# A change to a kernel

A Trainium2 kernel in raw Bass. Each change is traced through the code before it is run; then its result is given, and at the end why.

## The inputs

From the reference program:

~~~python
D_MODEL = 2048
BATCH = 1
SEQ = 256
DEPTH = 2
DEC_BATCH = 8
DEC_SEQ = 8
PAST_LEN = 2048
PAGE_SIZE = 128
BRANCH = D_MODEL // 2
N_BRANCH = 3
A_HEADS = 16
A_KV_HEADS = 4
A_HEAD_DIM = BRANCH // A_HEADS
A_GROUP = A_HEADS // A_KV_HEADS
WINDOW = 128
ROPE_THETA = 10000.0
POOL_WINDOWS = (2, 4, 8, 16)
POOL_GROUPS = 4
POOL_GROUP_DIM = BRANCH // POOL_GROUPS
POOL_HIST = 15
C_HEADS = 4
C_KEY = BRANCH // 2
C_DK = C_KEY // C_HEADS
C_DV = BRANCH // C_HEADS
C_GATE_RANK = 16
C_GATE_TAU = 16.0
GLA_CHUNK = 64
EPS = 1e-6
SPLITS = (BRANCH, A_KV_HEADS * A_HEAD_DIM, A_KV_HEADS * A_HEAD_DIM, BRANCH,
          BRANCH, BRANCH,
          C_KEY, C_KEY, BRANCH, C_GATE_RANK, BRANCH,
          N_BRANCH * D_MODEL)
IN_COLS = sum(SPLITS)
kernel_name = 'hybrid_swa_pool_gla_gated_step'
_drawn_inputs = setup_inputs
def setup_inputs(seed: int = 0) -> dict:
    key = jax.random.key(seed)
    ks = jax.random.split(key, 20)
    f32 = jnp.float32
    nrm = lambda k, shape: jax.random.normal(k, shape, dtype=f32)
    return {
        'x_prompt': nrm(ks[0], (BATCH, SEQ, D_MODEL)),
        'x_sample': nrm(ks[1], (DEC_BATCH, DEC_SEQ, D_MODEL)),
        'cache_a_k': nrm(ks[2], (DEPTH, DEC_BATCH, WINDOW, A_KV_HEADS, A_HEAD_DIM)),
        'cache_a_v': nrm(ks[3], (DEPTH, DEC_BATCH, WINDOW, A_KV_HEADS, A_HEAD_DIM)),
        'state_pool': nrm(ks[4], (DEPTH, DEC_BATCH, POOL_HIST, BRANCH)),
        'state_gla': nrm(ks[5], (DEPTH, DEC_BATCH, C_HEADS, C_DK, C_DV)),
        'norm_g': 1.0 + 0.02 * nrm(ks[6], (DEPTH, D_MODEL)),
        'w_in': nrm(ks[7], (DEPTH, D_MODEL, IN_COLS)) * D_MODEL ** -0.5,
        'q_norm_g': 1.0 + 0.02 * nrm(ks[8], (DEPTH, A_HEAD_DIM)),
        'k_norm_g': 1.0 + 0.02 * nrm(ks[9], (DEPTH, A_HEAD_DIM)),
        'sinks': nrm(ks[10], (DEPTH, A_HEADS)),
        'w_pool': nrm(ks[11], (DEPTH, POOL_GROUPS, POOL_GROUP_DIM, POOL_GROUP_DIM)) * POOL_GROUP_DIM ** -0.5,
        'pool_scale': 1.0 + 0.02 * nrm(ks[12], (DEPTH, BRANCH)),
        'w_gate_lr': nrm(ks[13], (DEPTH, C_GATE_RANK, C_KEY)) * C_GATE_RANK ** -0.5,
        'b_gate': 0.1 * nrm(ks[14], (DEPTH, C_KEY)),
        'gla_norm_g': 1.0 + 0.02 * nrm(ks[15], (DEPTH, C_DV)),
        'w_branch': nrm(ks[16], (DEPTH, N_BRANCH, BRANCH, D_MODEL)) * BRANCH ** -0.5,
        'w_out': nrm(ks[17], (DEPTH, D_MODEL, D_MODEL)) * D_MODEL ** -0.5,
    }
def setup_inputs(seed=0):
    import zlib
    import numpy as np
    out = dict(_drawn_inputs(seed))
    spreads = {}
    factors = {'q_norm_g': 58.575, 'sinks': 32.271, 'pool_scale': 7.561, 'gla_norm_g': 6.427}
    for name, (base, spread) in spreads.items():
        noise = np.random.default_rng([zlib.crc32(name.encode()), seed]).standard_normal(out[name].shape)
        drawn = base * np.exp(spread * noise) if base else spread * noise
        out[name] = __import__('jax').numpy.asarray(drawn.astype(out[name].dtype))
    for name, factor in factors.items():
        out[name] = (out[name] * factor).astype(out[name].dtype)
    return out
~~~

## The kernel

This version passes the check below. Parts that the changes do not touch are left out, as marked.

~~~python
from contextlib import ExitStack
import concourse.bass as bass
from concourse import mybir
F32 = mybir.dt.float32
F32R = mybir.dt.float32r
BF16 = mybir.dt.bfloat16
U8 = mybir.dt.uint8
ALU = mybir.AluOpType
ACT = mybir.ActivationFunctionType
AX = mybir.AxisListType
P = 128
DEPTH = 2
D = 2048
BRANCH = 1024
SEQ = 256
NB = 8
TS = 8
SMP = NB * TS
TOK = SEQ + SMP
KT_D = D // P
WINDOW = 128
# ... lines 22 to 24 left out
GH = 4
DK = 128
DV = 256
RANK = 16
# ... lines 29 to 31 left out
LEVELS = [1, 2, 4, 8, 16, 32, 64]
G_CQ, G_CK, G_CV, G_U, G_BZ, G_K, G_V, G_Q, G_CZ, G_AZ = 0, 2, 4, 8, 12, 16, 17, 18, 22, 26
# ... lines 34 to 36 left out
PAIRS = D // 256
# ... lines 38 to 48 left out
    return g if g < LR_AT // 4 else g + 1
LR_GROUP = LR_AT // 4
C_COS, C_SIN, C_IDENT, C_BLOCK, C_KEEP, C_INVC, C_BSEL, C_END = 0, 320, 640, 768, 896, 1216, 1280, 1288
R_NG, R_QG, R_KG, R_SINK, R_SSINK, R_PS, R_BG, R_GG, R_END = 0, 16, 17, 18, 34, 35, 43, 47, 49
def side_steps():
# ... lines 54 to 66 stand in the diff
    put(45, "second_chunk", 0, (0, 1, 2, 3))
    for k in range(8):
        put(53 + 2 * k, "sample_gla", k, (0, 1, 3))
    for k in range(2):
        put(69 + 2 * k, "gla_norm", k, (0, 1))
    put(72, "k_norm", 0, (2, 3))
    put(75, "kv_turn", 0, (2, 3))
# ... lines 74 to 88 stand in the diff
BANKS = {(n, k): banks for b in STEPS for n, k, banks in STEPS[b]}
# ... lines 90 to 100 stand in the diff
    return per_layer * l + k // STATES + 1
def slot_banks(j):
    return BANKS[("scores", j)]
def trunk(nc, ins, outs):
    with ExitStack() as ctx:
# ... lines 106 to 138 left out
        ones = place("ones", [P, P])
# ... lines 140 to 142 left out
        ta = place("ta", [P, 2, TOK])
# ... lines 144 to 156 left out
        o_c = place("o_c", [P, 8, TOK], at=mix0)
# ... lines 158 to 160 left out
        lev_e = place("lev_e", [P, GH, TOK], at=mix0 + 24 * T1)
        lev_k = place("lev_k", [P, GH, TOK], at=mix0 + 28 * T1)
# ... lines 163 to 174 left out
        squares = place("squares", [P, 4, TOK], at=part_c)
        w_gate = place("w_gate", [P, GH * DK], at=part_c + 12288 + 6144)
        cq = place("cq", [P, GH, TOK], at=part_a)
        ck = place("ck", [P, GH, TOK], at=part_a + 4 * T1)
# ... lines 179 to 185 left out
        side = ctx.enter_context(nc.psum_tensor("side", [P, 4, 512], F32))
# ... lines 187 to 196 left out
        gate_sigmoid = sem("gate_sigmoid")
        gated_hi = sem("gated_hi")
        exps_done = sem("exps_done")
        level_exp = sem("level_exp")
        level_k = sem("level_k")
# ... lines 202 to 233 left out
            def mark(self, *key):
                marks[key] = (self.s, self.value())
        def col(l, c, lo=0, hi=P):
            return par[lo:hi, l, c:c + 1]
        def two(t):
            return t.unsqueeze(1).to_broadcast([t.shape[0], 2, t.shape[1]])
# ... lines 240 to 248 left out
            return 2 * (BEATS * l + beat + 1)
        def segs(t3, B):
            n = TOK if B <= 4 else SEQ
            return t3[:, :, 0:n].rearrange("p h (a b) -> p h a b", b=2 * B), n // (2 * B)
# ... lines 253 to 258 stand in the diff
            v = Counted(dve, vec_done)
            given = [0]
            def from_act():
                given[0] += 1
                dve.wait_ge(act_given, loop_given[0] + given[0])
            loop_given = [0]
            free = [0]
            def split_lo(Q, s0):
                for s in range(2):
                    i = (2 * s0 + s) % 4
                    dve.wait_ge(hi_ready, Q * 2 + (s + 1))
                    dve.tensor_tensor(w_lo[i][:, :], raw[s0 % 4][:, 512 * s:512 * s + 512],
                                      w_hi[i][:, :].bitcast(F32), ALU.subtract).then_inc(lo_ready, 1)
# ... lines 272 to 284 left out
            v(dve.memset(ones[:, :], 1.0))
# ... lines 286 to 289 left out
            def first_x(j):
                from_act()
# ... lines 292 to 304 left out
            def take(l, g):
                G = GROUPS * l + group_no(g)
                end = last_half(l, first_beat(g) + 3)
                r2 = two(rstd[:, :])
                if g < G_CK:
                    read_group(l, G, end, lambda ps: dve.scalar_tensor_tensor(
                        cq[:, 2 * g:2 * g + 2, :], ps, float(DK) ** -0.5, r2, ALU.mult, ALU.mult))
                elif g < G_CV:
                    i = 2 * (g - G_CK)
                    read_group(l, G, end, lambda ps: dve.tensor_tensor(ck[:, i:i + 2, :], ps, r2, ALU.mult))
                elif g < G_U:
                    i = 2 * (g - G_CV)
                    read_group(l, G, end, lambda ps: dve.tensor_tensor(o_c[:, i:i + 2, :], ps, r2, ALU.mult))
                elif g < G_BZ:
                    pool_pair(l, g - G_U, G, end)
                elif g in (G_K, G_V) or G_Q <= g < G_CZ:
                    dst = ta if g != G_V else tb
                    if g == G_Q:
                        dve.wait_ge(kv_out, 48 * l + 48)
                    read_group(l, G, end, lambda ps: dve.tensor_tensor(dst[:, :, :], ps, r2, ALU.mult))
                else:
                    gate_pair(l, g, G, end)
                marks[("taken", l, g)] = (main_free, G + 1)
                if g < G_U or G_K <= g < G_CZ:
                    settle_group(G)
            pool_src = [None]
            def pool_pair(l, gi, G, end):
# ... lines 332 to 337 left out
                for t in range(2):
# ... lines 339 to 341 left out
                    last = dve.tensor_tensor(out, ps[:, t, SEQ:TOK].rearrange("p (b t) -> p b t", t=TS),
# ... lines 343 to 345 left out
                last.then_inc(main_free, 1)
# ... lines 347 to 377 left out
            def gate_product(l, g):
                n, o, i = gated_parts(g)
                if g == G_AZ:
                    from_act()
                dve.wait_ge(gate_sigmoid, len(GATED) * l + GATED.index(g) + 1)
                tt(ta[:, :, :], ta[:, :, :], tc[:, :, :], ALU.mult)
                tt(ta[:, :, :], ta[:, :, :], o[:, i:i + 2, :], ALU.mult)
                v.mark("gated", l, g)
            def gate_low(l, g):
                n, o, i = gated_parts(g)
                dve.wait_ge(gated_hi, len(GATED) * l + GATED.index(g) + 1)
                v(dve.tensor_tensor(br_lo[n][:, i:i + 2, :], ta[:, :, :], br_hi[n][:, i:i + 2, :].bitcast(F32),
                                    ALU.subtract))
                v.settle()
                v.mark("branch", l, g)
            def log_decay(l):
                wait_step(l, "gate", 0)
                for h in range(GH):
                    v(dve.tensor_scalar(lev_q[:, h, :], side[:, h, 0:TOK], col(l, R_BG + h), None, ALU.add))
                v.settle()
                v.mark("gate_in", l, 0)
            def log_decay_sum(l):
# ... lines 400 to 402 left out
                stt(lev_q[:, :, :], lev_e[:, :, :], -1.0 / 16.0, lev_q[:, :, :], ALU.mult, ALU.add)
                for h in range(GH):
                    v(dve.tensor_tensor_scan(cb[:, h, :], keep, lev_q[:, h, :], 0.0, ALU.mult, ALU.add))
# ... lines 406 to 409 left out
                v.mark("decay", l, 0)
            def level_prep(l, k):
                B = LEVELS[k - 1]
                e4, n = segs(lev_e, B)
# ... lines 414 to 422 stand in the diff
                w = segs(lev_e, B)[1] * 2 * B
                dve.wait_ge(level_exp, 7 * l + k)
                v(dve.tensor_tensor(odd_blocks(lev_q, B, 0, w), odd_blocks(cq, B, 0, w), odd_blocks(lev_e, B, 0, w), ALU.mult))
                v.mark("level", l, k)
            def level_take(l, k):
                wait_step(l, "level", k)
                B = LEVELS[k - 1] if k else 0
                for c in range(3 if k <= 3 else 2):
                    rows, n = (P, P) if c < 2 else (SMP, SMP)
                    att = (att_p[:, c, :] if c < 2 else att_s[0:SMP, :]).rearrange("p (h t) -> p h t", h=GH)
                    mask = gmask[0:rows, k:k + 1, 0:n]
                    got = side[0:rows, c, 0:GH * (n // 2 if k else n)].rearrange("p (h t) -> p h t", h=GH)
                    if k:
                        att, mask = odd_blocks(att, B), odd_blocks(mask, B)
                        got = got.rearrange("p h (a b) -> p h a b", b=B)
                    mask = mask.to_broadcast([rows, GH] + list(att.shape[2:]))
                    if B == 1:
# ... lines 440 to 443 left out
            def carry_prep(l):
                wait_step(l, "level", 7)
                dve.wait_ge(level_k, 7 * l + 7)
                from_act()
                tt(lev_q[:, :, :], cq[:, :, :], lev_e[:, :, :], ALU.mult)
                for h in range(GH):
                    for lo, hi, n in ((0, SEQ, P), (SEQ, TOK, TS)):
                        b3 = cb[:, h, lo:hi].rearrange("p (a b) -> p a b", b=n)
                        v(dve.tensor_tensor(lev_e[:, h, lo:hi].rearrange("p (a b) -> p a b", b=n),
                                            b3[:, :, n - 1:n].to_broadcast([P, (hi - lo) // n, n]), b3, ALU.subtract))
                v.settle()
                v.mark("end_gap", l, 0)
                from_act()
# ... lines 457 to 513 left out
            def prompt_softmax(l, j):
                p, small = probs[j % 2], smalls[j % 2]
                b0, b1 = slot_banks(j)
                wait_step(l, "scores", j)
# ... lines 518 to 550 left out
            def sample_softmax(l, k):
                p, small = probs[k % 2], smalls[k % 2]
                b0, = BANKS[("sample_scores", k)]
                wait_step(l, "sample_scores", k)
# ... lines 555 to 570 left out
            def sample_probs(l, k):
# ... lines 572 to 574 left out
                tt(small[:, 16:18], small[:, 12:14], small[:, 20:22], ALU.add)
# ... lines 576 to 581 left out
            def vector_part(l, beat):
# ... lines 583 to 593 left out
                if beat == 3:
                    from_act()
                if beat == LR_AT + 1:
# ... lines 597 to 599 left out
                    dve.tensor_tensor(ta[:, 0, :], group_psum(GROUPS * l + LR_GROUP)[:, 0, :], rstd[:, :],
                                      ALU.mult).then_inc(main_free, 1)
                    marks[("lr", l, 0)] = (main_free, GROUPS * l + LR_GROUP + 1)
                if beat == 12:
                    log_decay_sum(l)
                for g in gated_at(beat, 2):
# ... lines 606 to 616 stand in the diff
                for k in range(8):
                    if k and beat == 18 + 2 * k:
                        level_scale(l, k)
# ... lines 620 to 626 stand in the diff
                for name, k, _ in STEPS.get(beat, ()):
                    if name == "gate":
                        log_decay(l)
                    elif name == "level":
                        level_take(l, k)
# ... lines 632 to 642 left out
                    elif name == "gla_norm":
                        gla_scale(l, k)
                    elif name in ("k_norm", "q_norm"):
                        rope_pair(l, name, k)
                    elif name == "scores":
# ... lines 648 to 653 stand in the diff
                if beat == 34:
                    carry_prep(l)
# ... lines 656 to 661 stand in the diff
                b = 0
                for jj in range(2):
                    for n in range(3):
                        for part in range(6):
                            split_lo(i * 36 + (Q0 + b + 2), Q0 + b + 2)
                            b += 1
                            if part == 3:
                                dve.wait_ge(half_used, i * 72 + 2 * (Q0 + b))
                                dve.tensor_tensor(ta[:, :, :], group_psum(G0), two(rstd[:, :]),
                                                  ALU.mult).then_inc(main_free, 1)
                        dve.wait_ge(half_used, i * 72 + 2 * (Q0 + b))
                        from_act()
                        dst = tc if n == 0 else ta
# ... lines 675 to 678 left out
                        if n:
                            tt(tc[:, :, :], tc[:, :, :], ta[:, :, :], ALU.add)
# ... lines 681 to 685 left out
                    v(dve.tensor_tensor(lo, tc[:, :, :], hi.bitcast(F32), ALU.subtract))
            def out_body(l, i, py, last_layer):
                Q0 = BEATS * l + IN_BEATS + MIX_BEATS
                G0 = GROUPS * l + 1 + N_IN + 6 * PAIRS
                for jj in range(2):
# ... lines 691 to 694 left out
                    y = (ta, tb)[jj]
                    dve.wait_ge(res_in[jj], i * 16 + (64 * l + 16))
                    dve.wait_ge(half_used, i * 16 + 2 * (Q0 + 4 * jj + 4))
                    dve.tensor_tensor(y[:, :, :], y[:, :, :], group_psum(G0 + jj), ALU.add).then_inc(main_free, 1)
# ... lines 699 to 756 left out
        def _(act):
            a = Counted(act, act_done)
            def give(instruction):
                instruction.then_inc(act_given, 1)
                given[0] += 1
            given = [0]
            table = [None]
# ... lines 764 to 777 left out
            def vec(*key):
                wait_mark(act, *key)
            act.dma_start(par[:, :, :], ins["params"]).then_inc(params_in, 16)
            for j in range(8):
                act.dma_start(x_first[:, 2 * j:2 * j + 2, :], ins["x_pairs"][j]).then_inc(x_in[j], 16)
# ... lines 783 to 790 left out
            def first_x(j):
                act.wait_ge(x_in[j], 16)
                for t in range(2):
                    c = 2 * j + t
                    a(act.activation(xg_hi[:, c, :], x_first[:, c, :], ACT.Copy, scale=col(0, R_NG + c)))
                if j >= 2:
                    vec("squares_added", 0, j - 2)
                give(act.activation((tb, tc)[j % 2][:, :, :], x_first[:, 2 * j:2 * j + 2, :], ACT.Square))
            def ext_fill(l, gi):
                if gi == 0:
                    act.wait_ge(hist_in, 16 * l + 16)
                else:
                    vec("diff", l, gi - 1)
                    a.settle()
                for t in range(2):
                    a(act.activation(ext[:, t, 0:HIST], hist[:, 2 * gi + t, 0:HIST], ACT.Copy))
                    last = act.activation(
                        ext[:, t, HIST + SEQ:EXT].rearrange("p (b t) -> p b t", t=HIST + TS)[:, :, 0:HIST],
                        hist[:, 2 * gi + t, HIST:].rearrange("p (b t) -> p b t", t=HIST), ACT.Copy)
                    if t == 0:
                        a(last)
                give(last)
            def hist_take(l, gi):
                vec("ext_full", l, gi)
                act.wait_ge(act_given, given[0])
                for t in range(2):
                    a(act.activation(hist[:, 2 * gi + t, 0:HIST], ext[:, t, SEQ:SEQ + HIST], ACT.Copy))
                    a(act.activation(
                        hist[:, 2 * gi + t, HIST:].rearrange("p (b t) -> p b t", t=HIST),
                        ext[:, t, HIST + SEQ:EXT].rearrange("p (b t) -> p b t", t=HIST + TS)[:, :, TS:], ACT.Copy))
                a.mark("hist", l, gi)
            def gate_high(l, g):
                n, g0 = (BR_B, G_BZ) if g < G_K else (BR_C, G_CZ) if g < G_AZ else (BR_A, G_AZ)
# ... lines 824 to 829 stand in the diff
                        first_x(j)
                if beat == 3:
                    act.wait_ge(rms_done, l + 1)
                    marks[("rms_taken", l, 0)] = inverse_root(rstd[:, :], rms_psum, 1.0 / D)
                if beat in (35, 38, 42, 46):
# ... lines 835 to 852 stand in the diff
                        vec("gate_in", l, 0)
                        a(act.activation(lev_e[:, :, :], lev_q[:, :, :], ACT.Abs))
                        a.settle()
                        a(act.activation(lev_e[:, :, :], lev_e[:, :, :], ACT.Exp, scale=-1.0))
                        a.settle()
                        act.activation(lev_e[:, :, :], lev_e[:, :, :], ACT.Ln, bias=1.0).then_inc(softplus_done, 1)
# ... lines 859 to 867 left out
                    elif name == "k_turn":
# ... lines 869 to 874 left out
                    elif name == "first_chunk":
                        wait_step(l, name, k)
                        a(act.activation(s1[:, :, :], side[:, 0:2, :].rearrange("p b (h n) -> p (b h) n", h=2), ACT.Copy))
                        a(act.activation(o_c[:, :, 0:P], side[:, 2:4, :].rearrange("p b (c n) -> p (b c) n", c=4),
                                         ACT.Copy))
                        a.mark(name, l, k)
                    elif name == "second_chunk":
                        wait_step(l, name, k)
                        a(act.activation(o_c[:, :, P:SEQ], side[:, 0:2, :].rearrange("p b (c n) -> p (b c) n", c=4),
# ... lines 884 to 895 left out
                    elif name in ("k_norm", "q_norm"):
# ... lines 897 to 901 left out
                        for q in range(4):
                            ins = act.activation(tc[32 * q:32 * q + 32, :, :], ta[32 * (q ^ 1):32 * (q ^ 1) + 32, :, :],
                                                 ACT.Copy)
                            if q == 3:
                                ins.then_inc(swapped, 1)
# ... lines 907 to 914 left out
                    elif name == "scores":
                        p, small = probs[k % 2], smalls[k % 2]
                        use_ln_exp()
                        vec("masked", l, k)
                        for i in range(4):
                            lo, n = ((0, 256), (384, 256), (256, 128), (640, 128))[i]
                            a(act.activation(p[:, lo:lo + n], p[:, lo:lo + n], ACT.Exp, bias=small[:, 4 + i:5 + i],
                                             accum_out=small[:, 12 + i:13 + i]))
                        act.activation(small[:, 20:24], small[:, 8:12], ACT.Exp).then_inc(exps_done, 1)
                    elif name == "p_turn":
                        wait_step(l, name, k)
                        a(act.activation(probs[k % 2][:, :].rearrange("p (h k) -> p h k", h=2),
                                         side[:, banks[0]:banks[0] + 2, 0:384], ACT.Copy))
                        a.mark(name, l, k)
                    elif name == "pv":
                        wait_step(l, name, k)
                        a(act.activation(o_ab[:, k, 0:SEQ].rearrange("p (c t) -> p c t", c=2),
                                         side[:, banks[0]:banks[0] + 2, 384:512], ACT.Copy))
                        a.mark(name, l, k)
                    elif name == "sample_scores":
                        p, small = probs[k % 2], smalls[k % 2]
                        use_ln_exp()
                        vec("sample_masked", l, k)
                        for i in range(2):
                            a(act.activation(p[:, 192 * i:192 * i + 192], p[:, 192 * i:192 * i + 192], ACT.Exp,
                                             bias=small[:, 4 + i:5 + i], accum_out=small[:, 12 + i:13 + i]))
                        act.activation(small[:, 20:22], small[:, 8:10], ACT.Exp).then_inc(exps_done, 1)
                    elif name == "sample_p_turn":
                        wait_step(l, name, k)
                        s3 = side[:, banks[0], :].rearrange("p (b n) -> p b n", b=4)
                        p3 = probs[k % 2][:, 0:512].rearrange("p (b n) -> p b n", b=4)
                        a(act.activation(p3[:, 0:2, :], s3[:, 0:2, :], ACT.Copy))
                        a(act.activation(p3[0:SMP, 2:4, :], s3[0:SMP, 2:4, :], ACT.Copy))
                        a.mark(name, l, k)
                    elif name == "sample_pv" and k == 3:
                        wait_step(l, name, k)
# ... lines 951 to 968 stand in the diff
                    a(act.activation(edge[:, :, 0:2], cb[:, :, 0:SEQ].rearrange("p h (a b) -> p h a b", b=P)[:, :, :, P - 1],
                                     ACT.Exp))
                    a(act.activation(edge[:, :, 2:], cb[:, :, SEQ:TOK].rearrange("p h (a b) -> p h a b", b=TS)[:, :, :, TS - 1],
                                     ACT.Exp))
                    give(act.activation(lev_e[:, :, :], cb[:, :, :], ACT.Exp))
                    vec("end_gap", l, 0)
                    give(act.activation(lev_e[:, :, :], lev_e[:, :, :], ACT.Exp))
                for k in range(2):
# ... lines 977 to 984 stand in the diff
                        act.wait_ge(s, n)
                        if name == "q_norm":
                            vec("roped", l, ("q_norm", k - 1) if k else ("k_norm", 0))
                        a(act.activation(tc[:, :, :], ta[:, :, :], ACT.Square))
                        a.mark("head_squares", l, (name, k))
            def mix_body(l, i):
# ... lines 991 to 993 left out
                for jj in range(2):
                    for n in range(3):
                        for part in range(6):
                            split_hi(i * 36 + (Q0 + b + 2), Q0 + b + 2)
                            b += 1
                            if part == 3:
                                act.wait_ge(main_free, i * 12 + (G0 + 6 * jj + 2 * n + 1))
                                act.activation(tb[:, :, :], ta[:, :, :], ACT.Sigmoid).then_inc(act_given, 1)
            for l in range(DEPTH):
# ... lines 1003 to 1016 left out
                table[0] = None
# ... lines 1018 to 1026 left out
        def _(sp):
            def load(Q, s0):
                if s0 >= 4:
                    sp.wait_ge(lo_ready, Q * 2 - 6)
                sp.dma_start(raw[s0 % 4][:, :], ins["w_stream"][bass.ds(Q, 1)].rearrange("a p n -> (a p) n")
                             if not isinstance(Q, int) else ins["w_stream"][Q]).then_inc(raw_in[s0 % 4], 16)
# ... lines 1033 to 1041 left out
        def _(pool):
            def load(dst, src, s):
                pool.dma_start(dst, src).then_inc(s, 16)
            def store_y(l, j):
                pool.wait_ge(main_free, GROUPS * l + 1 + N_IN + 6 * PAIRS + j + 1)
                load((outs["y"] if l == DEPTH - 1 else ins["y_mid"])[j], (ta, tb)[j % 2][:, :, :], y_out[j % 2])
            load(const[:, :], ins["consts"], consts_in)
            load(amask_p[:, :], ins["amask_p"], consts_in)
            load(amask_s[:, :], ins["amask_s"], consts_in)
            load(gmask_f[:, :, :], ins["gmask"], consts_in)
            for l in range(DEPTH):
                if l:
                    pool.wait_ge(half_used, last_half(l - 1, IN_BEATS + MIX_BEATS - 1))
                load(w_gate[0:RANK, :], ins["w_gate"][l], w_gate_in)
                load(w_pool[:, :, :], ins["w_pool"][l], w_pool_in)
                if l:
                    pool.wait_ge(half_used, last_half(l - 1, BEATS - 1))
                else:
                    wait_mark(pool, "masks", 0, 0)
                load(hist[:, :, :], ins["hist"][l], hist_in)
# ... lines 1062 to 1075 stand in the diff
                s, n = marks[("hist", l, 3)]
                pool.wait_ge(s, n)
                load(outs["hist"][l], hist[:, :, :], hist_out)
                wait_mark(pool, "second_state", l, 0)
                load(outs["state_p"][l], s1[:, :, :], s2_out)
                for k in range(8):
                    wait_mark(pool, "sample_state", l, k)
                    load(outs["state_s"][l, k], state[:, k % STATES, :, :], state_out[k % STATES])
                    if 1 <= k and k - 1 + STATES < 8:
                        m = k - 1
                        pool.wait_ge(state_out[m % STATES], 16 * state_load(l, m))
                        load(state[:, m % STATES, :, :], ins["state"][l, m + STATES], state_in[m % STATES])
                for m in range(8 - STATES, 8):
                    pool.wait_ge(state_out[m % STATES], 16 * state_load(l, m))
                load(cache_k[:, :, :, :], ins["cache_k"][l], caches_in)
                load(cache_v[:, :, :], ins["cache_v"][l], caches_in)
                wait_mark(pool, "roped", l, ("k_norm", 0))
                load(outs["k_new"][l], k_a[:, :, P:TOK], kv_out)
                s, n = marks[("taken", l, G_V)]
# ... lines 1095 to 1098 left out
                for j in range(8):
                    slot = (ta, tb)[j % 2]
# ... lines 1101 to 1106 left out
                    load(slot[:, :, :], ins["x_pairs"][j] if l == 0 else ins["y_mid"][j], res_in[j % 2])
# ... lines 1108 to 1117 left out
        def _(pe):
# ... lines 1119 to 1150 left out
            def mm(out, lhsT, rhs, start=True, stop=True):
                return pe.matmul(out, lhsT, rhs, start=start, stop=stop)
# ... lines 1153 to 1172 left out
            def side_step(l, name, k, banks):
                free_banks(l, (name, k))
                wm = lambda *key: wait_mark(pe, *key)
                if name == "gate":
# ... lines 1177 to 1179 left out
                    for h in range(GH):
                        last = mm(side[:, h, 0:TOK], w_gate[0:RANK, DK * h:DK * h + DK], ta[0:RANK, 0, :])
                elif name == "level":
                    if k == 0:
                        wm("taken", l, G_CV - 1)
                        wm("decay", l, 0)
                        kk, qq = ck, cq
                    else:
                        wm("level", l, k)
                        pe.wait_ge(level_k, 7 * l + k)
                        kk, qq = lev_k, lev_q
                    for c in range(3 if k <= 3 else 2):
                        lo, n = (P * c, P) if c < 2 else (SEQ, SMP)
                        for h in range(GH):
# ... lines 1194 to 1199 left out
                            last = mm(side[0:n, c, m * h:m * h + m], kk[:, h, lo:lo + n], q)
                elif name == "v_turn_prompt":
                    wm("taken", l, G_CV + k)
                    for c in range(2):
                        for t in range(2):
                            last = turn(side[:, 3, 256 * c + P * t:256 * c + P * t + P],
                                        o_c[:, 2 * k + t, P * c:P * c + P])
                elif name == "v_turn_sample":
                    for t in range(2):
                        last = turn(side[0:SMP, 3, P * t:P * t + P], o_c[:, 2 * k + t, SEQ:TOK])
                elif name == "k_turn":
                    wm("carry", l, 0)
                    for h in range(GH):
                        for c in range(2):
                            turn(side[:, c, DK * h:DK * h + DK], lev_k[:, h, P * c:P * c + P])
                        last = turn(side[0:SMP, 2, DK * h:DK * h + DK], lev_k[:, h, SEQ:TOK])
                elif name == "pool":
                    wm("diff", l, k)
                    pe.wait_ge(w_pool_in, 16 * l + 16)
                    for t in range(2):
                        for c in range(2):
                            last = mm(side[:, 2 + t, 0:TOK], w_pool[:, 2 * k + c, P * t:P * t + P], diff[:, c, :],
                                      c == 0, c == 1)
                elif name == "first_chunk":
                    wm("k_turn", l, 0)
                    wm("v_turn_sample", l, 3)
                    wm("att", l, 7)
                    for h in range(GH):
                        mm(side[:, h // 2, 256 * (h % 2):256 * (h % 2) + 256], ko_tok[:, 0, DK * h:DK * h + DK],
                           v_gla[:, 0, DV * h:DV * h + DV])
                    for c in range(8):
                        last = mm(side[:, 2 + c // 4, P * (c % 4):P * (c % 4) + P], v_gla[:, 0, P * c:P * c + P],
                                  att_p[:, 0, P * (c // 2):P * (c // 2) + P])
                elif name == "second_chunk":
                    wm("first_chunk", l, 0)
                    for c in range(8):
                        h, out = c // 2, side[:, c // 4, P * (c % 4):P * (c % 4) + P]
                        mm(out, v_gla[:, 1, P * c:P * c + P], att_p[:, 1, P * h:P * h + P], True, False)
                        mm(out, s1[:, h, P * (c % 2):P * (c % 2) + P], lev_q[:, h, P:SEQ], False, True)
                    for h in range(GH):
                        last = mm(side[:, 2 + h // 2, 256 * (h % 2):256 * (h % 2) + 256],
                                  ko_tok[:, 1, DK * h:DK * h + DK], v_gla[:, 1, DV * h:DV * h + DV])
                elif name == "sample_gla":
# ... lines 1243 to 1245 left out
                    for t in range(2):
                        c = 2 * h + t
                        n = 32 * half
                        mm(side[:, 3, SMP * c + n:SMP * c + n + 32], v_gla[0:SMP, 2, P * c:P * c + P],
                           att_s[0:SMP, SMP * h + n:SMP * h + n + 32], True, False)
                        for b in range(4):
                            n = 32 * half + TS * b
                            mm(side[:, 3, SMP * c + n:SMP * c + n + TS], state[:, k % STATES, b, P * t:P * t + P],
                               lev_q[:, h, SEQ + n:SEQ + n + TS], False, b == 3)
                    for b in range(4):
                        last = mm(side[:, b // 2, 256 * (b % 2):256 * (b % 2) + 256], k_sel[0:SMP, b, :],
                                  v_gla[0:SMP, 2, DV * h:DV * h + DV])
# ... lines 1258 to 1265 stand in the diff
                        last = mm(side[:, 2 + t, 0:TOK], head_ones, tc[:, t, :])
                elif name == "kv_turn":
                    wm("taken", l, G_V)
                    for t in range(2):
                        for c in range(2):
                            turn(side[:, 2, 256 * c + P * t:256 * c + P * t + P], tb[:, t, P * c:P * c + P])
                        last = turn(side[0:SMP, 3, P * t:P * t + P], tb[:, t, SEQ:TOK])
                elif name == "scores":
                    wm("roped", l, ("q_norm", k // 2))
                    kt = k // 4
                    for i in range(2):
                        rows = slice(HD * i, HD * i + HD)
                        mm(side[:, banks[i], 0:256], q_a[rows, k, P:SEQ], k_a[rows, kt, 0:SEQ])
                        last = mm(side[:, banks[i], 256:384], q_a[rows, k, 0:P], k_a[rows, kt, 0:P])
                elif name == "p_turn":
                    wm("probs", l, k)
                    for i in range(2):
                        for c in range(3):
                            last = turn(side[:, banks[i], P * c:P * c + P],
                                        probs[k % 2][:, 384 * i + P * c:384 * i + P * c + P])
                elif name == "pv":
                    wm("p_turn", l, k)
                    wm("kv_turn", l, 0)
                    p = probs[k % 2]
                    for i in range(2):
# ... lines 1291 to 1294 left out
                        early, late = side[rows, banks[0], 384:512], side[rows, banks[1], 384:512]
                        mm(late, v_tok[:, 0, vc], p[:, n:n + P], True, False)
                        mm(late, v_tok[:, 1, vc], p[:, n + P:n + 2 * P], False, True)
                        last = mm(early, v_tok[:, 0, vc], p[:, n + 2 * P:n + 3 * P])
                elif name == "sample_scores":
                    pe.wait_ge(caches_in, 32 * l + 32)
                    for b in range(2):
                        for i in range(2):
# ... lines 1303 to 1305 left out
                            last = mm(out[:, WINDOW:], qs, k_a[:, i, SEQ:TOK])
                elif name == "sample_p_turn":
                    wm("sample_probs", l, k)
                    p = probs[k % 2]
                    for b in range(2):
                        turn(side[:, banks[0], P * b:P * b + P], p[:, 192 * b:192 * b + WINDOW])
                        last = turn(side[0:SMP, banks[0], 256 + P * b:384 + P * b], p[:, 192 * b + WINDOW:192 * b + 192])
                elif name == "sample_pv":
                    wm("sample_p_turn", l, k)
                    p = probs[k % 2]
                    for b in range(2):
                        for kv in range(KVH):
# ... lines 1318 to 1323 left out
                            last = mm(out, v_tok[0:SMP, 2, vc], p[0:SMP, 256 + P * b + 32 * kv:256 + P * b + 32 * kv + 32],
                                      False, True)
                last.then_inc(step_done, 1)
# ... lines 1327 to 1329 left out
            for l in range(DEPTH):
                for beat in range(IN_BEATS):
# ... lines 1332 to 1346 left out
                    if beat == 3:
# ... lines 1348 to 1350 left out
                        mm(rms_psum, ones[:, :], sq_sum[:, :]).then_inc(rms_done, 1)
                    for name, k, banks in STEPS.get(beat, ()):
                        side_step(l, name, k, banks)
                wait_mark(pe, "branch", l, G_AZ - 1)
# ... lines 1355 to 1413 left out
    for k, B in enumerate(LEVELS):
        gm[:, k + 1] = (i // (2 * B) == j // (2 * B)) & (i % (2 * B) < B) & (j % (2 * B) >= B)
    return c, am, asm, gm
def kernel(**inputs):
# ... lines 1418 to 1461 left out
    ck = x["cache_a_k"].reshape(DEPTH, NB, WINDOW, 2, P)
# ... lines 1463 to 1484 left out
    ins = {n: nc.dram_tensor(f"in_{n}", a.shape, mybir.dt.from_np(a.dtype), kind="ExternalInput").ap()
           for n, a in feeds.items()}
    ins["y_mid"] = nc.dram_tensor("y_mid", (PAIRS, P, 2, TOK), F32, kind="Internal").ap()
# ... lines 1488 to 1501 left out
~~~

## The check

Each version is built for the chip and then run in the instruction-level simulator with its race detector on. The run must end, and the outputs must be finite and agree with the reference within bounds. A version can fail by a data race, a semaphore race, a deadlock, NaN or inf, wrong values, a read of memory that it has not written, or a refusal by the build. The simulator fills memory that was never written with NaN and refuses most reads of bytes that still belong to an earlier tile.

## Change 1, to the kernel above

~~~diff
--- before.py
+++ after.py
@@ -54,13 +54,13 @@
     at = {}
     def put(beat, name, k, banks):
         at.setdefault(beat, []).append((name, k, banks))
-    put(10, "gate", 0, (0, 1, 2, 3))
+    put(10, "gate", 0, tuple(range(8)))
     for k in range(8):
         put(19 + 2 * k, "level", k, (0, 1, 2) if k <= 3 else (0, 1))
     for k in range(4):
         put(22 + 4 * k, "v_turn_prompt", k, (3,))
         put(23 + 4 * k, "v_turn_sample", k, (3,))
-    put(36, "k_turn", 0, (0, 1, 2))
+    put(37, "k_turn", 0, (0, 1, 2))
     for k in range(4):
         put(39 + 4 * k + k // 3, "pool", k, (2, 3))
     put(41, "first_chunk", 0, (0, 1, 2, 3))
@@ -74,15 +74,15 @@
     for k in range(4):
         put(79 + 4 * k, "q_norm", k, (2, 3))
     for j in range(8):
-        n, banks = (82 + 4 * j, (0, 1)) if j < 3 else (93 + 2 * (j - 3), ((2, 3), (0, 1))[(j - 3) % 2])
-        put(n, "scores", j, banks)
-        put(n + 2, "p_turn", j, banks)
-        put(n + 3, "pv", j, banks)
+        n, pair = (82 + 4 * j, 0) if j < 3 else (93 + 2 * (j - 3), (2, 0)[(j - 3) % 2])
+        put(n, "scores", j, (pair, pair + 1))
+        put(n + 3, "p_turn", j, (pair, pair + 1))
+        put(n + 4, "pv", j, (pair + 4, pair + 5))
     for k in range(4):
         n = 103 + 2 * k
-        put(n, "sample_scores", k, ((0,), (1,))[k % 2])
-        put(n + 2, "sample_p_turn", k, ((0,), (1,))[k % 2])
-        put(n + 3, "sample_pv", k, (2,))
+        put(n, "sample_scores", k, (k % 2,))
+        put(n + 3, "sample_p_turn", k, (k % 2, k % 2 + 4))
+        put(n + 4, "sample_pv", k, (2, 6))
     return at
 STEPS = side_steps()
 ORDER = [(n, k) for b in sorted(STEPS) for n, k, _ in STEPS[b]]
@@ -90,11 +90,11 @@
 STEP_NO = {s: i for i, s in enumerate(ORDER)}
 N_STEPS = len(ORDER)
 TAKE = {g: first_beat(g) + 3 for g in range(N_IN)}
-TAKE.update({27: 115, 28: 118})
+TAKE.update({27: 116, 28: 119})
 TAKEN_AT = {b: g for g, b in TAKE.items()}
 GATED = [g for g in range(N_IN) if G_BZ <= g < G_K or g >= G_CZ]
 def gated_at(beat, stage):
-    wait = {G_AZ: 3}
+    wait = {G_AZ: 4}
     return [g for g in GATED if TAKE[g] + wait.get(g, 0) + stage == beat and g != GATED[-1]]
 def state_load(l, k):
     per_layer = len(range(k % STATES, 8, STATES))
@@ -253,6 +253,8 @@
         def odd_blocks(t3, B, lo=0, hi=None):
             t4 = t3[:, :, lo:hi].rearrange("p h (a b) -> p h a b", b=2 * B)
             return t4[:, :, :, B:2 * B]
+        def even_blocks(t3, B, n):
+            return t3[:, :, 0:n].rearrange("p h (a b) -> p h a b", b=2 * B)[:, :, :, 0:B]
         block = ctx.enter_context(nc.Block())
         @block.vector
         def _(dve):
@@ -414,9 +416,7 @@
                 b4, _ = segs(cb, B)
                 if k > 1:
                     dve.wait_ge(level_k, 7 * l + k - 1)
-                for h in range(GH):
-                    v(dve.tensor_tensor(e4[:, h], b4[:, h],
-                                        b4[:, h, :, B - 1:B].to_broadcast([P, n, 2 * B]), ALU.subtract))
+                v(dve.tensor_tensor(e4, b4, b4[:, :, :, B - 1:B].to_broadcast([P, GH, n, 2 * B]), ALU.subtract))
                 v.mark("level_gap", l, k)
             def level_scale(l, k):
                 B = LEVELS[k - 1]
@@ -606,11 +606,8 @@
                     gate_low(l, g)
                 for g in gated_at(beat, 1):
                     gate_product(l, g)
-                if beat in TAKEN_AT:
+                if TAKEN_AT.get(beat, G_CZ) < G_CZ:
                     take(l, TAKEN_AT[beat])
-                if beat == TAKE[GATED[-1]]:
-                    gate_product(l, GATED[-1])
-                    gate_low(l, GATED[-1])
                 for gi in range(4):
                     if beat == TAKE[G_U + gi] + 1:
                         pool_diff(l, gi)
@@ -620,7 +617,8 @@
                 for name, k, _ in STEPS.get(beat - 1, ()):
                     if name in ("k_norm", "q_norm"):
                         rope_end(l, name, k)
-                    elif name == "scores":
+                for name, k, _ in STEPS.get(beat - 2, ()):
+                    if name == "scores":
                         prompt_probs(l, k)
                     elif name == "sample_scores":
                         sample_probs(l, k)
@@ -648,6 +646,11 @@
                         prompt_softmax(l, k)
                     elif name == "sample_scores":
                         sample_softmax(l, k)
+                if TAKEN_AT.get(beat, 0) >= G_CZ:
+                    take(l, TAKEN_AT[beat])
+                if beat == TAKE[GATED[-1]]:
+                    gate_product(l, GATED[-1])
+                    gate_low(l, GATED[-1])
                 for k in range(1, 8):
                     if beat == 17 + 2 * k:
                         level_prep(l, k)
@@ -656,6 +659,10 @@
                 for k in range(8):
                     if beat == 51 + 2 * k:
                         sample_sel(l, k)
+                if beat in (68, 70):
+                    from_act()
+                    v(dve.tensor_tensor(squares[:, 0:4:2, :], squares[:, 0:4:2, :], squares[:, 1:4:2, :], ALU.add))
+                    v.mark("squares", l, (beat - 68) // 2)
             def mix_body(l, i, py):
                 Q0 = BEATS * l + IN_BEATS
                 G0 = GROUPS * l + 1 + N_IN
@@ -824,6 +831,17 @@
                 i = 2 * (g - g0)
                 vec("gated", l, g)
                 act.activation(br_hi[n][:, i:i + 2, :], ta[:, :, :], ACT.Copy).then_inc(gated_hi, 1)
+            def gate_take(l, g):
+                if G_U <= g < G_BZ:
+                    hist_take(l, g - G_U)
+                if g in GATED:
+                    if g == G_CZ:
+                        vec("roped", l, ("q_norm", 3))
+                    vec("taken", l, g)
+                    act.activation(tc[:, :, :], ta[:, :, :], ACT.Sigmoid).then_inc(gate_sigmoid, 1)
+                    table[0] = None
+                if g == GATED[-1]:
+                    gate_high(l, g)
             def scalar_part(l, beat):
                 if l == 0 and beat < 2:
                     for j in range(4 + 2 * beat, 6 + 2 * beat):
@@ -835,18 +853,8 @@
                     ext_fill(l, {35: 0, 38: 1, 42: 2, 46: 3}[beat])
                 for g in gated_at(beat, 1):
                     gate_high(l, g)
-                if beat in TAKEN_AT:
-                    g = TAKEN_AT[beat]
-                    if G_U <= g < G_BZ:
-                        hist_take(l, g - G_U)
-                    if g in GATED:
-                        if g == G_CZ:
-                            vec("roped", l, ("q_norm", 3))
-                        vec("taken", l, g)
-                        act.activation(tc[:, :, :], ta[:, :, :], ACT.Sigmoid).then_inc(gate_sigmoid, 1)
-                        table[0] = None
-                    if g == GATED[-1]:
-                        gate_high(l, g)
+                if TAKEN_AT.get(beat, G_CZ) < G_CZ:
+                    gate_take(l, TAKEN_AT[beat])
                 for name, k, banks in STEPS.get(beat, ()):
                     if name == "gate":
                         use_ln_exp()
@@ -951,18 +959,15 @@
                         give(act.activation(o_ab[:, :, SEQ:TOK], side[:, 2, :].rearrange("p (c n) -> p c n", c=8),
                                             ACT.Copy))
                         marks[(name, l, k)] = (act_given, given[0])
+                if TAKEN_AT.get(beat, 0) >= G_CZ:
+                    gate_take(l, TAKEN_AT[beat])
                 for k in range(1, 8):
                     if beat == 17 + 2 * k:
                         B = LEVELS[k - 1]
                         e4, n = segs(lev_e, B)
                         vec("level_gap", l, k)
-                        for h in range(GH):
-                            a(act.activation(e4[:, h, :, 0:B], e4[:, h, :, 0:B], ACT.Exp, scale=-1.0))
-                            ins = act.activation(e4[:, h, :, B:2 * B], e4[:, h, :, B:2 * B], ACT.Exp)
-                            if h == GH - 1:
-                                ins.then_inc(level_exp, 1)
-                            else:
-                                a(ins)
+                        a(act.activation(e4[:, :, :, 0:B], e4[:, :, :, 0:B], ACT.Exp, scale=-1.0))
+                        act.activation(e4[:, :, :, B:2 * B], e4[:, :, :, B:2 * B], ACT.Exp).then_inc(level_exp, 1)
                 if beat == 34:
                     vec("level", l, 7)
                     act.wait_ge(level_k, 7 * l + 7)
@@ -977,8 +982,7 @@
                     if beat == 68 + 2 * k:
                         if k:
                             wait_step(l, "gla_norm", 0)
-                        a(act.activation(squares[:, :, :], o_c[:, 4 * k:4 * k + 4, :], ACT.Square))
-                        a.mark("squares", l, k)
+                        give(act.activation(squares[:, :, :], o_c[:, 4 * k:4 * k + 4, :], ACT.Square))
                 for name, k, at in [("k_norm", 0, 70)] + [("q_norm", k, 77 + 4 * k) for k in range(4)]:
                     if beat == at:
                         s, n = marks[("taken", l, G_K if name == "k_norm" else G_Q + k)]
@@ -1062,14 +1066,16 @@
                 load(outs["k_window"][l], ins["cache_k_tok"][l, :, TS:WINDOW, :], window_out)
                 load(outs["new_v_s"][l, :, 0:WINDOW - TS, :], ins["cache_v_tok"][l, :, TS:WINDOW, :], window_out)
                 for k in range(1, 8):
-                    w = segs(lev_e, LEVELS[k - 1])[1] * 2 * LEVELS[k - 1]
+                    B = LEVELS[k - 1]
+                    w = segs(lev_e, B)[1] * 2 * B
                     s, n = marks[("taken", l, G_CV - 1)]
                     if k == 1:
                         pool.wait_ge(s, n)
                     else:
                         pool.wait_ge(step_done, N_STEPS * l + STEP_NO[("level", k - 1)] + 1)
                     pool.wait_ge(level_exp, 7 * l + k)
-                    pool.tensor_tensor(lev_k[:, :, 0:w], ck[:, :, 0:w], lev_e[:, :, 0:w], ALU.mult).then_inc(level_k, 1)
+                    kk, kc, ke = (z[:, :, 0:w] if k == 1 else even_blocks(z, B, w) for z in (lev_k, ck, lev_e))
+                    pool.tensor_tensor(kk, kc, ke, ALU.mult).then_inc(level_k, 1)
                 wait_mark(pool, "carry", l, 0)
                 for k in range(STATES):
                     load(state[:, k, :, :], ins["state"][l, k], state_in[k])
@@ -1258,8 +1264,7 @@
                 elif name == "gla_norm":
                     wm("squares", l, k)
                     for i in range(2):
-                        for t in range(2):
-                            last = mm(side[:, i, 0:TOK], ones[:, :], squares[:, 2 * i + t, :], t == 0, t == 1)
+                        last = mm(side[:, i, 0:TOK], ones[:, :], squares[:, 2 * i, :])
                 elif name in ("k_norm", "q_norm"):
                     wm("head_squares", l, (name, k))
                     for t in range(2):
~~~

### Trace

1. The diff in order.
- STEPS: "gate" now names banks 0..7. "k_turn" moves 36→37. "scores" takes (pair, pair+1). "p_turn" moves to n+3 on the same pair. "pv" moves to n+4 on (pair+4, pair+5). "sample_p_turn" names (k%2, k%2+4) and "sample_pv" names (2, 6).
- TAKE: 27 and 28 move one beat later; the G_AZ wait becomes 4.
- `even_blocks` is new: a view of B columns out of every 2B.
- `level_prep`: four per-head subtractions become one, lev_e from cb.
- `vector_part`: takes of g >= G_CZ move behind the step loop; `prompt_probs` and `sample_probs` run two beats after their scores.
- Beats 68 and 70: DVE adds squares planes 1 and 3 into 0 and 2.
- ACT: `gate_take` is split out and moved late for g >= G_CZ; the level exponentials are merged; the squares increment act_given through `give`.
- Pool: for k >= 2, lev_k is written in even blocks only.
- PE: "gla_norm" uses one matmul per plane.

2. "level" exponentials. Does merging keep the level_exp count? Before, only h == GH-1 incremented it; now the single second instruction does, so it is still one per k. The earlier half goes through `a(...)` on the same engine and writes other columns; ACT is strict FIFO, and the passing code likewise put the increment on the last instruction of the run. The operands are p, h, a, b: one partition dim and three free dims, all in SBUF. `odd_blocks(...)` already gives DVE that form. The count closes at 7 per layer.

3. `level_prep`: e4 and b4 are [P, 4, n, 2B] and the broadcast is `[P, GH, n, 2 * B]`. For k=1, B=1, width 320: n=160, 2B=2. For k=4, B=8, width 256: n=16, 2B=16. For k=7, B=64: n=2, 2B=128. The shapes agree. The write to lev_e for k>1 follows `dve.wait_ge(level_k, 7 * l + k - 1)`, so Pool has finished reading.

4. Pool even blocks. Are odd blocks of lev_k unwritten when PE reads the whole of `kk[:, h, lo:lo + n]`? At k=1 the full `z[:, :, 0:w]`, w=320, is written, so every byte holds a finite value. At k=2, B=2, columns 0,1 of each 4 are renewed and 2,3 keep older products. The stale columns are stationary columns, hence output rows i with i % 2B >= B. The mask builder has `(i % (2 * B) < B)`, which excludes those rows. The level_take mask instruction for B>1 is partly left out, but the stale values are ck times decays no greater than one, so finite. At k=7, width 256, rows 64..127 of each 128 are stale and masked. The wait on step "level" k-1 is unchanged, so PE has read the old lev_k.

5. "gla_norm": do the squares meet their readers in order? ACT writes planes 0..3, `give` increments act_given, DVE does `from_act()`, adds 1 into 0 and 3 into 2, and marks "squares". PE waits `wm("squares", l, k)` and reads planes 0 and 2. For k=1 ACT first executes `wait_step(l, "gla_norm", 0)`, so PE has read the sums. The in-place add overlaps its input exactly, as other tt calls do. Both SBUF inputs start in partition 0, the same quadrant. One give and one `from_act` are added per k; the ordering of gives around beats 68 and 70 shows no other printed give in between.

6. Delayed takes. Is the tc sigmoid ahead of its producer? `gate_take` waits `vec("taken", l, g)`, and DVE's take of the same beat now stands after its step loop. ACT's own steps also stand before it, so softmax no longer sits behind the take on either queue. The last gate runs take, product and low in that order on DVE, and ACT runs sigmoid then `gate_high`. These agree.

7. Softmax delay. Scores j=3 at 93, probs at 95, p_turn at 96, pv at 97. Scores j=5 also falls at 97 on the same pair; the loop puts pv 3 in the beat list before scores 5, so PE issues pv first. PE's p_turn waits `wm("probs", l, k)`, marked at beat 95. probs has two slots: j=5 reuses slot 1 at beat 97; the lines of `prompt_softmax` that guard that reuse are left out.

8. PSUM indices. What values do the new bank tuples feed as subscripts? The tensor is `side = ... psum_tensor("side", [P, 4, 512], F32)`: planes 0..3, untouched by the diff. "gate" does not subscript with its tuple: it uses `side[:, h, 0:TOK]`, h = 0..3. "p_turn" uses `banks[i]` of (pair, pair+1), at most 3. "sample_p_turn" uses banks[0] = k%2. The visible part of "sample_pv" does not use 6.

9. "pv" is different. For j=0 pair is 0 and the tuple is (4, 5). For j=3 pair is 2 and the tuple is (6, 7). For j=7 n=101, pair 2, again (6, 7). ACT's unchanged line reads `side[:, banks[0]:banks[0] + 2, 384:512]`, with banks from `for name, k, banks in STEPS.get(beat, ())`. That is planes 4:6 or 6:8 of a tensor with four.

10. Could something reduce these numbers to 0..3 first? On PE, `side_step(l, name, k, banks)` passes the tuple straight on, and "pv" uses `side[rows, banks[0], 384:512], side[rows, banks[1], 384:512]`, planes 4 and 5. Four lines there (1291 to 1294) are left out, but on ACT nothing is left out between `elif name == "pv":` and the slice. No printed line takes a remainder by 4, and neither place has a hunk. The hunk offsets around the ACT place are consistent, and no hunk covers either place, so no edit is hidden. The names 4..7 look meant as labels for columns 384:512 of banks 0..3, to free them separately, but the consumers use them as plane numbers.

11. A second consequence, if the labels were mapped: pv's columns 384:512 and the scores' columns 0:384 share a physical bank, and the bookkeeping would see them as different. The Trainium skill's PSUM page says collisions go by bank and quadrant, even at disjoint columns. `free_banks` is left out, so this stays possible only. It is also met later than step 9.

12. Weighing. The level, squares and take changes close on their waits. The certain fault is that all eight "pv" steps subscript `side` past its fourth plane, on ACT and, from the printed lines, on PE, on every schedule. It is met while the instructions are being formed, as an access out of bounds; a builder check refusing the slice is the neighbouring form. The forecast is failure by an out-of-bounds access of `side`.

Verdict before the run: it reads memory that it has not written, or goes out of bounds (chance of passing: 5 in 100).

### Result

The version was refused by the build.

~~~text
IndexError: slice (Some(4), Some(6), None) for dimension 1 is out of range [0, 4] for [128, 4, 512]
  line 1494, in kernel: trunk(nc, ins, outs)
  line 763, in trunk: @block.scalar
  line 1018, in _: scalar_part(l, beat)
  line 940, in scalar_part: side[:, banks[0]:banks[0] + 2, 384:512], ACT.Copy))
~~~

## Trying a fix

Step 9 found it: for pv 0, `banks[0]:banks[0] + 2` is the message's 4:6, against side's four planes. Step 11 shows mapped labels could hide same-bank overlap, so pv needs its real pair; "gate", "sample_p_turn" and "sample_pv" drop labels then left without purpose.

~~~diff
--- before.py
+++ after.py
@@ -55,5 +55,5 @@
     def put(beat, name, k, banks):
         at.setdefault(beat, []).append((name, k, banks))
-    put(10, "gate", 0, tuple(range(8)))
+    put(10, "gate", 0, (0, 1, 2, 3))
     for k in range(8):
         put(19 + 2 * k, "level", k, (0, 1, 2) if k <= 3 else (0, 1))
@@ -78,10 +78,10 @@
         put(n, "scores", j, (pair, pair + 1))
         put(n + 3, "p_turn", j, (pair, pair + 1))
-        put(n + 4, "pv", j, (pair + 4, pair + 5))
+        put(n + 4, "pv", j, (pair, pair + 1))
     for k in range(4):
         n = 103 + 2 * k
         put(n, "sample_scores", k, (k % 2,))
-        put(n + 3, "sample_p_turn", k, (k % 2, k % 2 + 4))
-        put(n + 4, "sample_pv", k, (2, 6))
+        put(n + 3, "sample_p_turn", k, (k % 2,))
+        put(n + 4, "sample_pv", k, (2,))
     return at
 STEPS = side_steps()
~~~

Every plane subscript becomes 0 to 3, and the later beats remain. The risk is a wait between steps of one beat: for example, pv 3 and scores 5 meet at 97, and pv 6 and sample_scores 0 at 103. In both, pv is entered first for PE and ACT, so no cycle appears. Left-out guards of the later takes, softmax slots and squares could still hide a second fault. Chance of passing: 77 in 100.

The patched version passed the check.

The run confirms that real planes in the pv step let the build finish, and that the waits close in the simulator; the patched version was not run on a chip. The patch cures the fault and gives up the separate labels for columns 384:512. Label removals in "gate", "sample_p_turn" and "sample_pv" were not tested alone.

## Why change 1 failed

A slice must lie within the tensor's dimension, and the build enforces it: that rule comes from the message, and the size from the code. Before the change, the pv step took the same tuple as its scores, (0, 1) or (2, 3), so each label was also a valid plane number.

On a chip. The build refuses this version, so no program exists and nothing reaches a chip.

The trace in hindsight. Steps 8 to 10 reached the cause, with the right tuple and the right ACT line. Step 10's "No printed line takes a remainder by 4" is false as worded: `(2 * s0 + s) % 4` and `P * (c % 4)` do, but neither acts on `banks`, so its conclusion holds. Step 12 chose the wrong kind of failure: it wrote "It is met while the instructions are being formed", yet ranked an out-of-bounds access above "a builder check refusing the slice".

The printed code favoured the refusal. `banks` is a Python tuple, and `side[...]` is sliced while `trunk` builds the kernel, so a size check there acts before any simulated access exists.

Step 7 left the reuse of `probs` open, although printed lines point to its order: PE issues pv 3 before scores 5, and `prompt_softmax` calls `wait_step(l, "scores", j)` near its start. The body of `wait_step` is left out, so that order is only likely. Step 11's possible second fault, labels treating one bank as two, is absent from the patched version, whose pv names the scores' own pair.

To carry over. When a change gives bank tuples new numbers, follow each tuple to every subscript that uses it and compare with the tensor's dimension. A constant slice beyond it is refused while the kernel is built, so it counts as a build refusal and not as an access at run time.
